# A change to a kernel

A Trainium2 kernel in raw Bass. Each change is traced through the code before it is run; then its result is given, and at the end why.

## The inputs

From the reference program:

~~~python
D_MODEL = 1024
BATCH = 1
SEQ = 256
DEPTH = 2
GRID_W = 64
CTX_LEN = 256
EPS = 1e-6
F32 = jnp.float32
MLA_HEADS = 4
MLA_Q_RANK = 256
MLA_KV_RANK = 128
MLA_NOPE = 64
MLA_ROPE = 32
MLA_V = 64
MLA_QK = MLA_NOPE + MLA_ROPE
Q_BLOCK = 128
ROPE_BASE = 10000.0
HG_HEADS = 4
HG_DK = 64
HG_DV = 64
ML_HEADS = 4
ML_DK = 64
ML_DV = 64
RT_HEADS = 4
RT_DK = 64
RT_DV = 64
CHUNK = 64
N_BRANCH = 4
BRANCH_W = 256
D_FF = 4 * D_MODEL
IN_SIZES = (
    MLA_Q_RANK, MLA_KV_RANK, MLA_ROPE,
    HG_HEADS * HG_DK, HG_HEADS * HG_DV, HG_HEADS * HG_DK, HG_HEADS * HG_DK, HG_HEADS * HG_DV,
    ML_HEADS * ML_DK, ML_HEADS * ML_DK, ML_HEADS * ML_DV, ML_HEADS * ML_DV, 4 * ML_HEADS,
    RT_HEADS * RT_DK, RT_HEADS * RT_DK, RT_HEADS * RT_DV, RT_HEADS * RT_DV,
    N_BRANCH * D_MODEL,
)
IN_WIDTH = sum(IN_SIZES)
kernel_name = 'hybrid_mla_hgrn2_mlstm_retention_dit'
~~~

The reference program's inputs, by name, type and shape:

~~~text
x: float32 [1, 256, 1024]
c: float32 [1, 1024]
ctx: float32 [1, 256, 1024]
c_ctx: float32 [1024]
w_mod: float32 [2, 1024, 6144]
b_mod: float32 [2, 6144]
norm1_g: float32 [2, 1024]
norm2_g: float32 [2, 1024]
w_in: float32 [2, 1024, 7856]
mla_qa_g: float32 [2, 256]
mla_kva_g: float32 [2, 128]
w_uq: float32 [2, 256, 384]
w_ukv: float32 [2, 128, 512]
mla_qn_g: float32 [2, 96]
mla_kn_g: float32 [2, 96]
hg_lb_raw: float32 [2, 256]
hg_norm_g: float32 [2, 64]
ml_gate_b: float32 [2, 16]
ml_norm_g: float32 [2, 64]
rt_decay_logit: float32 [2, 2, 4]
rt_norm_g: float32 [2, 64]
w_branch: float32 [2, 4, 256, 1024]
w_out: float32 [2, 1024, 1024]
w_ff1: float32 [2, 1024, 4096]
w_ff2: float32 [2, 4096, 1024]
~~~

## The kernel

This version passes the check below. Parts that the changes do not touch are left out, as marked.

~~~python
from contextlib import ExitStack
import concourse.bass as bass
from concourse import mybir
ALU = mybir.AluOpType
ACT = mybir.ActivationFunctionType
F32 = mybir.dt.float32
F32R = mybir.dt.float32r
BF16 = mybir.dt.bfloat16
U16 = mybir.dt.uint16
AX_X = mybir.AxisListType.X
P = 128
D = 1024
KD = D // P
LAT = 256
T = 512
DEPTH = 2
HEADS = 4
HD = 64
# ... lines 19 to 23 left out
MERGES = [(l, n, m) for l in range(DEPTH) for n in (2 - 1, 2, 3, 0) for m in range(KD)]
SLOTS = 3
SLOT = KD * 256 + 2 * 256
# ... lines 27 to 40 left out
class Signal:
    def __init__(self, sem, reached):
        self.sem, self.reached, self.count, self.events = sem, reached, 0, {}
    def up(self, event):
        self.count += 1
        self.events[event] = self.count
        return self.sem, 1
    def at(self, event):
        return self.sem, self.reached.get(event, 1)
def extra(l, stage, i):
# ... lines 51 to 71 stand in the diff
ML_FILL = (5, 6, 7)
def rt_fill(l, n):
    return (n,) if l == 0 else (2 * n, 2 * n + 1)
PARTED = [("in", n) for n in ("hff", "hfb", "hv", "hg", "mq", "mk", "mv", "mo", "rq", "rk", "rv", "rg")]
PARTED += [("gate", HG, j) for j in range(4)] + [("in", "kv"), ("in", "ql")]
PARTED += [("gate", n, j) for n in (ML, RT, MLA) for j in range(4)] + [("out", b) for b in range(4)]
VALUES = ("hv", "mv", "rv")
FF_STEPS = 4 * KD
def part_key(l, part):
    return (part[0], l) + part[1:]
def part_product(l, part):
    kind, j = part[0], part[-1]
    if kind == "in":
        return j, l, 3 if j in VALUES else 1
    return ("wo", l, 2 * j + 1) if kind == "out" else ("gt", l, part[1], 2 * j + 1)
# ... lines 87 to 93 left out
def ff_block(l, f):
    half, i = divmod(f, 2 * KD)
    return ("ff1", l, KD * half + i) if i < KD else ("ff2", l, i - KD, half)
# ... lines 97 to 101 left out
def weight_plan():
    plan = []
# ... lines 104 to 133 left out
def build(nc, io, reached):
    with ExitStack() as ctx:
        def sb(name, cols, dt=F32):
            return ctx.enter_context(nc.sbuf_tensor(name, [P, cols], dt))
        signals = {}
# ... lines 139 to 145 stand in the diff
        par = sb("par", 2 * NPAR)
        SQ = sb("SQ", 2 * T)[:, :].rearrange("p (a t) -> p a t", a=2)
        RS = sb("RS", 2 * T)[:, :].rearrange("p (a t) -> p a t", a=2)
        SG = sb("SG", 3 * T)[:, :].rearrange("p (a t) -> p a t", a=3)
        zero4 = sb("zero4", 4)[:, :]
        aroot = sb("aroot", 8 + 32)
        bsum = sb("bsum", 16)[:, :].rearrange("p (g x) -> p g x", g=2)
        broot = sb("broot", 16)[:, :].rearrange("p (g x) -> p g x", g=2)
        asum = sb("asum", 16)[:, :].rearrange("p (g x) -> p g x", g=2)
        lden = sb("lden", 16)
        cs = sb("cs", KD * 2)
        wide = sb("wide", KD * 46)[:, :].rearrange("p (k c) -> p k c", k=KD)
        mrow = sb("mrow", 256)[:, :]
        modt = sb("modt", 2 * 96)
        coef = sb("coef", 2 * 32)
# ... lines 161 to 171 stand in the diff
        OUT = OUT[:, :].rearrange("p (n j t) -> p n j t", n=2, j=2)
        PS = [ctx.enter_context(nc.psum_tensor(f"ps{b}", [P, T], F32)) for b in range(ROTATING + 2)]
        def unit(i, n=1):
            return arena[:, i * T:(i + n) * T]
        def tab(name, rows=P):
            a, b = TF[name]
            return tf[0:rows, a:b]
# ... lines 179 to 181 left out
        def prm(l, name, rows=P):
            a, b = PAR[name]
            return par[0:rows, l * NPAR + a:l * NPAR + b]
        csv = cs[:, :].rearrange("p (k s) -> p k s", k=KD)
        modv = modt[:, :].rearrange("p (l m s) -> p l m s", l=2, m=48)
        coefv = coef[:, :].rearrange("p (l w k s) -> p l w k s", l=2, w=2, k=KD)
# ... lines 188 to 191 left out
        def part(i, n):
# ... lines 193 to 214 left out
        LATE = unit(0, 4).rearrange("p (h t) -> p h t", h=HEADS)
# ... lines 216 to 219 left out
        PT = [unit(20, n).rearrange("p (h c t) -> p h c t", h=HEADS, c=n) for n in (4, 2)]
# ... lines 221 to 255 left out
        ACOS, ASIN = unit(27)[0:QK, 0:LAT], unit(27)[0:QK, LAT:T]
        AQL = unit(22, 2).rearrange("p (j t) -> p j t", j=2)
        AKV = unit(24)
        AV = unit(25, 2).rearrange("p (s f) -> p s f", s=4)
        AQ = unit(28, 4).rearrange("p (h t) -> p h t", h=HEADS)
        AK = unit(32, 4).rearrange("p (h t) -> p h t", h=HEADS)
        AP_ = [unit(36 + i) for i in range(4)]
        APT = [unit(i, 2).rearrange("p (s t) -> p s t", s=4) for i in (40, 42, 13, 15)]
        product = signal("product")
        loaded = [signal(f"loaded{i}") for i in range(SLOTS)]
        s_const = signal("constants_loaded")
        s_input = [signal(f"input_loaded{i}") for i in range(2)]
        s_masks = signal("masks_loaded")
        s_first = [signal(f"first_modulation_loaded{i}") for i in range(2 * FIRST)]
        s_rtab = signal("retention_tables_loaded")
# ... lines 271 to 276 stand in the diff
        s_nrm = signal("normed")
        s_h = signal("mixer_input")
        s_pa = signal("projected_scalar")
        s_pv = signal("projected_vector")
        s_hd = signal("hgrn_decayed")
# ... lines 282 to 310 left out
        plan = weight_plan()
        place = {key: n for n, key in enumerate(plan)}
        blocks_last = reached.get("block_last", {})
        new_last = {}
        frees = reached.get("frees", {})
        new_frees = {}
        banks = reached.get("banks", {})
# ... lines 318 to 325 stand in the diff
                return [(0, KD * (b - a), io["w_in"][l, :, KD * a:KD * b])] + last
            if kind == "gate":
                n, j = key[2], key[3]
                a = KD * (GATES0 + n * D + j * 256)
                return [(0, 2048, io["w_in"][l, :, a:a + 2048]),
                        (2048, 2560, io["w_branch"][l, :, (4 * n + j) * 512:(4 * n + j + 1) * 512])]
            if kind == "up":
                return [(0, 768, io["w_uq"][l]), (768, 1280, io["w_ukv"][l])]
            if kind == "out":
                return [(0, 2048, io["w_out"][l, :, key[2] * 2048:(key[2] + 1) * 2048])]
            if kind == "ff1":
                return [(0, 2048, io["w_ff1"][l, :, key[2] * 2048:(key[2] + 1) * 2048])]
            n = 2 * key[2] + key[3]
            return [(0, 2048, io["w_ff2"][l, :, n * 2048:(n + 1) * 2048])]
        slot_count = [0] * SLOTS
        ready = []
        for n, key in enumerate(plan):
            slot_count[n % SLOTS] += 16 * len(sources(key))
            ready.append(slot_count[n % SLOTS])
        def weights(pe, key, cols=None):
            n = place[key]
            pe.wait_ge(loaded[n % SLOTS].sem, ready[n])
            return ring[:, (n % SLOTS) * SLOT:(n % SLOTS + 1) * SLOT]
        FW, BW = slice(0, 64), slice(64, P)
# ... lines 350 to 362 left out
        def _(pe):
            turn = [0]
            holder = {}
            def bank(name, fixed=None):
                b = ROTATING + fixed if fixed is not None else turn[0] % ROTATING
                turn[0] += fixed is None
                before = holder.get(b)
# ... lines 370 to 381 left out
            def split(l, part):
                kind, c = part[0], 256
# ... lines 384 to 387 left out
            def parted(key, l, part, j, x_hi, x_lo, n, first=None, m=P):
# ... lines 389 to 391 left out
                for k in range(KD):
                    if j == 0 and k % 4 == 0:
                        pe.wait_ge(*s_ml.at(("w", l, part, k // 4)))
# ... lines 395 to 444 left out
            def modulation(key):
                pack = pack_of(key)
                i = key[2] - pack[1]
                w = weights(pe, key)[:, 0:2048].rearrange("p (k c) -> p k c", k=KD)
                ps = bank(("mrow", pack), fixed=1) if i == 0 else PS[ROTATING + 1]
                modulate_rows(ps, w, i, i == 0, key == pack_end(pack)).then_inc(*product.up(key))
                new_last[key] = key
            def modulation_columns(pack):
                n = pack[2]
                pe.wait_ge(*s_row.at(("row", pack)))
                ps = bank(("mcol", pack))
                for j in range(2):
                    last = pe.matmul(ps[:, j * 2 * n:(j + 1) * 2 * n], mrow[:, j * P:(j + 1) * P], tab("sel")[:, 0:2 * n],
                                     start=True, stop=True)
                last.then_inc(*product.up(("mcol", pack)))
            def first_rows(i):
                if i == 0:
                    pe.wait_ge(*s_sil.at("wide"))
                ps = bank(("mrow", i), fixed=-2 + i % 2)
                for x in range(2):
                    pe.wait_ge(s_first[2 * i + x].sem, 16)
# ... lines 466 to 498 left out
            def norm_sum(l, w):
                n = T if (w == 0 or l == 0) else LAT
                if l == 0 and w == 0:
                    ps = bank(("ss", l, w, 0), fixed=0)
                    pe.wait_ge(*s_sum.at(("sum", l, w, KD - 1)))
# ... lines 504 to 508 left out
                pe.wait_ge(*s_sum.at(("sum", l, w, KD - 2)))
# ... lines 510 to 616 left out
            def hgrn_values(l):
# ... lines 618 to 621 left out
                for j in range(2):
                    ps = bank(("o", HG, l, j), fixed=j)
                    for i in range(2 * rounds):
# ... lines 625 to 634 left out
                        blocks = [(PT[l][:, :, i, :], i), (XP1[:, :, other * P:(other + 1) * P], other)]
# ... lines 636 to 654 left out
            def mlstm_rows(l):
                pe.wait_ge(*s_lv.at(("before", l, 1, 3)))
# ... lines 657 to 688 left out
            def mlstm(l):
                nt = T if l == 0 else LAT
                pe.wait_ge(*s_lv.at(("rows", l)))
# ... lines 692 to 707 left out
            def mlstm_values(l, h):
                for d in range(2):
                    ps = bank(("lo", l, h, d))
                    pe.wait_ge(*s_lv.at(("prob", l, h, d)))
                    for g in range(2 if l == 0 else 1):
                        for i in range(2):
                            own = [s for s in range(2) if (s <= i if d == 0 else s >= i)]
                            blocks = [(4 + s if g else s, 2 * g + s) for s in own]
# ... lines 716 to 892 left out
            pe.wait_ge(s_const.sem, 16 * CONSTS)
            for l in range(DEPTH):
# ... lines 895 to 899 left out
                first_products(l)
                def fill(tiles):
                    for name, j in tiles:
                        proj(l, name, j)
                        if j == (1 if name in VALUES else 0):
# ... lines 905 to 912 stand in the diff
                for L in LEVELS:
                    hgrn_level(l, L)
                    fill(FILL[L])
                hgrn_cross(l)
                fill(FILL[128])
# ... lines 918 to 923 left out
                if l == 0:
                    modulation_columns(PACKS[0])
# ... lines 926 to 959 left out
                for b in range(4):
                    for j in range(2):
                        parted(("wo", l, 2 * b + j), l, ("out", b), j, A_HI, A_LO, nt,
                               "a" if b + j == 0 else None)
                        if l == 0 and b + j == 0:
                            modulation_columns(PACKS[2])
                    new_last[("out", l, b)] = ("wo", l, 2 * b + 1)
                norm_sum(l, 1)
                ff_first(l)
# ... lines 969 to 978 stand in the diff
                key = plan[n]
                if n >= SLOTS and blocks_last:
# ... lines 981 to 986 stand in the diff
                    sp.dma_start(ring[:, base + a:base + b], src).then_inc(loaded[n % SLOTS].sem, 16)
            sp.dma_start(csv, io["c"]).then_inc(s_const.sem, 16)
            sp.dma_start(par[:, :], io["params"]).then_inc(s_const.sem, 16)
            sp.dma_start(tf[:, :], io["tables"]).then_inc(s_const.sem, 16)
            for i in range(2):
                sp.dma_start(X[:, 4 * i:4 * i + 4], io["x"][:, 4 * i:4 * i + 4]).then_inc(s_input[i].sem, 16)
# ... lines 993 to 999 stand in the diff
            load_first(1)
            load_first(2)
            load_first(3)
            load(2)
            sp.dma_start(tb[:, :], io["tables16"]).then_inc(s_masks.sem, 16)
            for n in range(3, len(plan)):
                load(n)
                if plan[n][0] == "gate" and plan[n][2:] == (HG, 1):
                    l = plan[n][1]
# ... lines 1009 to 1014 stand in the diff
                        sp.dma_start(io["spill"][:, ks], X[:, ks, 0:LAT]).then_inc(s_spill[i].sem, 16)
                if plan[n][0] == "gate" and plan[n][2:] == (RT, 2):
                    l = plan[n][1]
                    sp.wait_ge(*s_og.at(("og", RT, l, 1)))
                    if l:
                        for i in range(2):
                            sp.wait_ge(s_spill[i].sem, 16)
                    sp.dma_start(XR[:, :, 0:LAT] if l else XR, io["spill"] if l else io["x"]).then_inc(s_xr.sem, 16)
                if plan[n][0] == "up":
                    sp.wait_ge(*s_og.at(("og", HG, plan[n][1], 1)))
                    sp.dma_start(unit(27)[0:QK], io["tables_mla"]).then_inc(s_atab.sem, 16)
            sp.wait_ge(*s_x.at(("x", DEPTH - 1, 1, KD - 1)))
            sp.dma_start(io["out"], X[:, :, 0:LAT]).then_inc(s_out.sem, 16)
            sp.wait_ge(s_out.sem, 16)
        @block.scalar
        def _(act):
            def square(l, w, k):
                n = T if (w == 0 or l == 0) else LAT
                if l == 0 and w == 0 and k % 4 == 0:
                    act.wait_ge(s_input[k // 4].sem, 16)
# ... lines 1035 to 1046 left out
            def norm(l, w):
# ... lines 1048 to 1063 left out
                for s in range(1 if l == 0 and w == 0 else n // LAT):
# ... lines 1065 to 1070 left out
                    act.activation(r, r, ACT.Exp, scale=-0.5).then_inc(*s_sq.up(("rt", l, w, s)))
# ... lines 1072 to 1076 left out
                for k in range(KD):
                    for s in range(n // LAT):
# ... lines 1079 to 1082 left out
                        a = slice(s * LAT, (s + 1) * LAT)
# ... lines 1084 to 1087 left out
                    if l == 0 and w == 0 and k % 2 == 0 and k // 2 + 1 < FIRST:
                        first_rows(k // 2 + 1)
            def first_rows(i):
                ps = read(act, ("mrow", i))
                freed(("mrow", i), "modulation_rows", ("row", i))
                if i >= 2:
# ... lines 1094 to 1099 stand in the diff
                    act.wait_ge(*product.at(("mcol", PACKS[PACKS.index(pack) - 1])))
                freed(("mrow", pack), "modulation_rows", ("row", pack))
                act.activation(mrow, PS[ROTATING + 1][:, 0:256], ACT.Copy).then_inc(*s_row.up(("row", pack)))
            def part_high(l, part):
# ... lines 1104 to 1109 stand in the diff
                h = KD * (b - a) // 2
                for x in range(2):
                    act.activation(hi[:, h * x:h * (x + 1)], raw[:, h * x:h * (x + 1)], ACT.Copy)\
                        .then_inc(*s_mh.up(("w", l, part, x)))
            def hgrn_halves(l):
                act.wait_ge(*s_hp.at(("pt", l, 32, 1, 1 - l)))
                for j in range(2 if l == 0 else 1):
                    for d, (rows, t) in enumerate(((FW, BW), (BW, FW))):
                        ps = read(act, ("hl", l, 64, d, j))
                        freed(("hl", l, 64, d, j), "hgrn_cross", ("x64", l, d, j))
                        o = PT[l][rows].rearrange("p h c t -> p (h c) t")[:, 8 * j:8 * j + 8, t]
                        act.activation(o, ps[rows, :].rearrange("p (x t) -> p x t", x=8), ACT.Copy)\
                            .then_inc(*s_hx.up(("x64", l, d, j)))
            def gate_high(l):
                raw = weights(act, ("in", l, "mo"))[:, 2048:2048 + KD * 16].rearrange("p (k c) -> p k c", k=KD)
# ... lines 1125 to 1129 left out
            def merged_high(l, ks):
                nt = T if l == 0 else LAT
                for k in ks:
                    act.wait_ge(*s_ma.at(("acc", l, MLA, k)))
                    act.activation(A_HI[:, k, 0:nt], ACC[:, k, 0:nt], ACT.Copy, scale=0.5).then_inc(*s_mh.up(("a", l, k)))
            def split_high(l, f):
                if f == 2:
                    act.wait_ge(*product.at(("wo", l, 5)))
# ... lines 1138 to 1203 left out
            def branch_features(n, l):
# ... lines 1205 to 1216 left out
                for j in range(2):
                    act.wait_ge(*s_oa.at(("oln", n, l, j)))
                    act.activation(RS[:, j, 0:nt], RS[:, j, 0:nt], ACT.Exp, scale=-0.5).then_inc(*s_oa.up(("ort", n, l, j)))
            def branch_tokens(l):
                rounds = range(2 if l == 0 else 1)
                act.wait_ge(*s_lp.at(("add", l, HEADS - 1)))
                for g in rounds:
                    src = LOT[:, 2 * g:2 * g + 2, :, :].rearrange("p s h f -> p (s h f)")
                    act.activation(SQ[:, g, :], src, ACT.Square).then_inc(*s_oa.up(("osq", ML, l, g)))
# ... lines 1226 to 1228 left out
                for g in rounds:
                    act.wait_ge(*s_ov.at(("sum", ML, l, g)))
                    act.activation(broot[:, g, :], bsum[:, g, :], ACT.Sqrt, bias=tab("eps"), scale=1.0 / HD)\
                        .then_inc(*s_oa.up(("ort", ML, l, g)))
            def merge(l, n, ms=range(KD)):
                nt = T if l == 0 else LAT
                for m in ms:
# ... lines 1236 to 1240 left out
                    if i >= 3:
                        before = MERGES[i - 3]
                        act.wait_ge(*(s_mv.at(("mp", *before)) if before[1] == HG else s_ma.at(("acc", *before))))
                    act.activation(SG[:, i % 3, 0:nt], ps[:, 0:nt], ACT.Tanh, scale=0.5).then_inc(*s_sg.up(("sg", l, n, m)))
                    if n == MLA and m >= 2:
                        merged_high(l, [m - 2])
            def log_sigmoid_parts(a, b, src):
                act.activation(a, src, ACT.Abs).then_inc(*s_la.up(("ls", "abs", act_step[0])))
                act.wait_ge(*s_la.at(("ls", "abs", act_step[0])))
                act.activation(a, a, ACT.Exp, scale=-1.0).then_inc(*s_la.up(("ls", "exp", act_step[0])))
# ... lines 1251 to 1267 left out
            def mlstm(l):
# ... lines 1269 to 1272 left out
                act.activation(EMT[:, 0:nt // P, :], ps[:, 0:nt // 2].rearrange("p (s g) -> p s g", g=64), ACT.Exp,
                               scale=-1.0).then_inc(*s_la.up(("em", l)))
# ... lines 1275 to 1285 left out
            def retention_decay(l, h):
                if h == 0:
                    act.wait_ge(s_rtab.sem, 16 * (l + 1))
                    act.wait_ge(*s_rv.at(("lgam", l)))
                for d, (far, e) in enumerate(((RADF, RD[h]), (RADB, RDB))):
                    if h and d:
                        act.wait_ge(*s_rp.at(("d", l, h - 1)))
                    act.activation(e, far, ACT.Exp, scale=lgam(l, d, h)).then_inc(*s_ra.up(("e", l, h, d)))
            def mla_keys(l):
# ... lines 1295 to 1298 left out
                act.activation(SQ[:, 0, :], ps[:, :], ACT.Square).then_inc(*s_aa.up(("kvsq", l)))
# ... lines 1300 to 1325 left out
            def mla_head_norms(l):
# ... lines 1327 to 1341 left out
                for x in range(2):
# ... lines 1343 to 1352 left out
                    for h in range(HEADS):
                        r = AP_[h][0:QK, 0:n]
                        act.wait_ge(*s_aa.at(("hln", l, x, h)))
                        act.activation(r, r, ACT.Exp, scale=-0.5).then_inc(*s_aa.up(("hrt", l, x, h)))
                merge(l, ML, [4])
            def mla_exp(l, h, g, n):
                w = T if g == 0 else LAT
                for i in range(2):
# ... lines 1361 to 1366 left out
                    act.activation(AP_[c][:, 0:w], ps[:, 0:w], ACT.Exp, bias=sm[:, 52 + c:53 + c], scale=QK ** -0.5,
                                   accum_out=asum[:, g, 4 * i + h:4 * i + h + 1]).then_inc(*s_aa.up(("exp", l, h, g, i)))
# ... lines 1369 to 1379 left out
            act.wait_ge(s_const.sem, 16 * CONSTS)
            act.wait_ge(*s_mod.at("zero"))
            act.activation(wide[:, :, 14:16], csv, ACT.Silu).then_inc(*s_sil.up("wide"))
            act.wait_ge(*s_mod.at("lbdiff"))
            act.activation(lbt[:, 4:8], lbt[:, 0:4], ACT.Sigmoid).then_inc(*s_sil.up("lb"))
            retention_decays()
            for l in range(DEPTH):
                nt = T if l == 0 else LAT
                norm(l, 0)
                part_high(l, ("in", "hq"))
                for name in ("hff", "hfb", "hq"):
                    for j in range(2):
                        evac(l, name, j)
                    if name == "hfb":
# ... lines 1394 to 1401 stand in the diff
                    evac(l, "hg", j)
                part_high(l, ("in", "mk"))
                for j in range(2):
                    evac(l, "mq", j)
                part_high(l, ("in", "mv"))
# ... lines 1407 to 1450 left out
                if l == 0:
                    modulation_rows(PACKS[2])
# ... lines 1453 to 1455 left out
                for f in range(FF_STEPS):
                    first = ff_block(l, f)[0] == "ff1"
                    if first:
                        hidden(l, 2 * ff_block(l, f)[2])
                    m = f - 3 * KD
                    if m > 0 and l + 1 < DEPTH:
                        square(l + 1, 0, m - 1)
                    if 0 < f and f + 2 < FF_STEPS:
# ... lines 1464 to 1471 stand in the diff
                n = T if (w == 0 or l == 0) else LAT
                if l == 0 and w == 0:
                    for k in range(1, KD):
                        sum_square(l, w, k)
                    for i in range(2):
                        dve.wait_ge(s_input[i].sem, 16)
# ... lines 1478 to 1480 left out
                raw = NR if w else ACC
# ... lines 1482 to 1499 left out
            def input_low(l, w, k):
# ... lines 1501 to 1503 left out
                if l and not w:
                    dve.wait_ge(s_spill[k // 6].sem, 16)
# ... lines 1506 to 1511 left out
            def sum_square(l, w, k):
                n = T if (w == 0 or l == 0) else LAT
                dve.wait_ge(*s_sq.at(("sq", l, w, k)))
                if k > 1:
                    dve.wait_ge(*s_sum.at(("sum", l, w, k - 1)))
                dve.tensor_tensor(ACC[:, 0, 0:n], ACC[:, 0, 0:n], ACC[:, k, 0:n], ALU.add)\
                    .then_inc(*s_sum.up(("sum", l, w, k)))
            def part_low(l, part):
# ... lines 1520 to 1524 left out
                for x in range(2):
                    c = slice(h * x, h * (x + 1))
                    dve.wait_ge(*s_mh.at(("w", l, part, x)))
                    dve.tensor_tensor(lo[:, c], raw[:, c], hi[:, c], ALU.subtract).then_inc(*s_ml.up(("w", l, part, x)))
# ... lines 1529 to 1555 left out
            def first_modulation(i):
                ps = read(dve, ("mcol", i))
                freed(("mcol", i), "modulation", ("first", i))
                m = modv[:, 0, 0:16, :].rearrange("p (x q j) s -> p q j x s", x=2, q=FIRST)[:, i]
                b = prm(0, "bmod")[:, 0:16].rearrange("p (x q j) -> p q j x", x=2, q=FIRST)[:, i]
                dve.tensor_tensor(m, ps[:, 0:8].rearrange("p (j x s) -> p j x s", j=2, x=2),
                                  b.unsqueeze(3).broadcast_to([P, 2, 2, 2]), ALU.add).then_inc(*s_mod.up(("first", i)))
                dve.wait_ge(*s_mod.at(("first", i)))
                k = slice(2 * i, 2 * i + 2)
                dve.scalar_tensor_tensor(out=coefv[:, 0, 0, k], in0=modv[:, 0, 8 + 2 * i:10 + 2 * i, :], scalar=1.0,
# ... lines 1566 to 1571 stand in the diff
                freed(("mcol", pack), "modulation", pack)
                m = slice(2 * b, 2 * b + 2 * n)
                dve.tensor_tensor(modv[:, l, m, :].rearrange("p (x j) s -> p j x s", j=2),
                                  ps[:, 0:4 * n].rearrange("p (j x s) -> p j x s", j=2, x=n),
                                  prm(l, "bmod")[:, m].rearrange("p (x j) -> p j x", j=2).unsqueeze(3).broadcast_to([P, 2, n, 2]),
                                  ALU.add).then_inc(*s_mod.up(pack))
                for w, scale in ((0, 4), (1, 16)):
                    if (l or w) and b <= scale < b + n:
                        dve.wait_ge(*s_mod.at(pack))
                        if pack[1] + n < scale + 4:
                            continue
                        dve.scalar_tensor_tensor(out=coefv[:, l, w], in0=modv[:, l, 24 * w + 8:24 * w + 16, :], scalar=1.0,
                                                 in1=prm(l, ("g1", "g2")[w]).unsqueeze(2).broadcast_to([P, KD, 2]),
                                                 op0=ALU.add, op1=ALU.mult).then_inc(*s_mod.up(("coef", l, w)))
                        dve.wait_ge(*s_mod.at(("coef", l, w)))
# ... lines 1587 to 1618 left out
            def hgrn_place(l, L):
                if L == 0:
                    if l == 0:
                        dve.wait_ge(s_masks.sem, 16)
# ... lines 1623 to 1645 left out
            def hgrn_decay0(l):
# ... lines 1647 to 1651 left out
                for queries, r, side in ((LATE, FW, "late"), (EARLY, BW, "early")):
                    q = queries[r, :, 0:nt]
                    dve.tensor_tensor(q, q, FT[r, :, 0:nt], ALU.mult).then_inc(*s_hd.up((side, l, 1)))
            def scale(tile, rows, t0, t1, L):
# ... lines 1656 to 1663 left out
            def gate_product(l, L):
# ... lines 1665 to 1668 left out
                dve.tensor_tensor(F_AT[2 * L], f[:, :, :, 0], f[:, :, :, 1], ALU.mult).then_inc(*s_hd.up(("gate", l, 2 * L)))
            def decay(l, L):
# ... lines 1671 to 1673 left out
                for tile, side in ((LATE, "late"), (EARLY, "early")):
                    dve.wait_ge(*s_hd.at((side, l, L)))
                    rows = slice(0, P) if l == 0 or L < 128 else FW if tile is LATE else BW
                    scale(tile, rows, 0, T if l == 0 else LAT, L).then_inc(*s_hd.up((side, l, 2 * L) if l == 0 or L < 128 else
                                                                                   ("lat" + side, l, 2 * L)))
            def context_decay(l, L):
                for tile, side, rows in ((LATE, "late", BW), (EARLY, "early", FW)):
                    if L > 1:
                        dve.wait_ge(*s_hd.at(("ctx" + side, l, L)))
                    scale(tile, rows, LAT, T, L).then_inc(*s_hd.up(("ctx" + side if L < 128 else side, l, 2 * L)))
# ... lines 1684 to 1700 left out
            def branch_tokens(l):
                rounds = range(2 if l == 0 else 1)
                for g in rounds:
                    dve.wait_ge(*s_oa.at(("osq", ML, l, g)))
                    dve.tensor_reduce(bsum[:, g, :], SQ[:, g, :].rearrange("p (x f) -> p x f", f=HD), AX_X, ALU.add)\
                        .then_inc(*s_ov.up(("sum", ML, l, g)))
# ... lines 1707 to 1740 left out
            def mlstm_gates(l):
# ... lines 1742 to 1752 left out
                for d, seq in ((0, (2, 3, 0, 1)), (1, (3, 2, 1, 0))):
                    dve.wait_ge(*s_lv.at(("logf", l)))
                    last = dve.tensor_copy(lbefore[:, seq[1], d, :], logf[:, seq[0], d, :])
                    for i in (1, 2):
                        last.then_inc(*s_lv.up(("before", l, d, i)))
                        dve.wait_ge(*s_lv.at(("before", l, d, i)))
                        last = dve.tensor_tensor(lbefore[:, seq[i + 1], d, :], lbefore[:, seq[i], d, :],
                                                 logf[:, seq[i], d, :], ALU.add)
                    last.then_inc(*s_lv.up(("before", l, d, 3)))
# ... lines 1762 to 1770 left out
            def mlstm_rows(l):
                rows = slice(0, 64)
# ... lines 1773 to 1775 left out
                dve.tensor_copy(SQ[rows, 0, :], ps[rows, :]).then_inc(*s_lv.up(("grow", l)))
                dve.wait_ge(*s_lv.at(("grow", l)))
                dve.memset(RS[rows, 0, :], 0.0).then_inc(*s_lv.up(("mz", l)))
# ... lines 1779 to 1789 left out
                dve.tensor_tensor(RS[rows, 1, :], ps[rows, :], RS[rows, 0, :], ALU.add).then_inc(*s_lv.up(("rows", l)))
# ... lines 1791 to 1816 left out
            def mlstm_out(l, h):
                n = 4 if l == 0 else 2
                for d in range(2):
# ... lines 1820 to 1834 left out
                    else:
                        if h >= 2:
                            dve.wait_ge(*s_lp.at(("add", l, h - 2)))
# ... lines 1838 to 1846 left out
            def retention_turn(l):
                for x, src in enumerate((RQ, RK)):
                    ps = read(dve, ("rr", l, x))
                    freed(("rr", l, x), "retention_vector", ("sin", l, x))
                    dve.wait_ge(s_rtab.sem, 16 * (l + 1))
                    tmp = unit(20).rearrange("p (j t) -> p j t", j=2)
                    v = src[:, :, 0:LAT]
                    dve.tensor_tensor(tmp, ps[:, :].rearrange("p (j t) -> p j t", j=2),
                                      RSIN.unsqueeze(1).broadcast_to([P, 2, LAT]), ALU.mult).then_inc(*s_rv.up(("sin", l, x)))
# ... lines 1856 to 1858 left out
                    dve.tensor_tensor(v, v, tmp, ALU.add).then_inc(*s_rv.up(("rot", l, x)))
                    dve.wait_ge(*s_rv.at(("rot", l, x)))
            def retention_probs(l, j):
                for b in range(3 if l == 0 else 2):
                    for h in (2 * j, 2 * j + 1):
# ... lines 1864 to 1867 left out
                        dve.scalar_tensor_tensor(out=RPTS[h][b], in0=ps[:, :], scalar=HD ** -0.5,
                                                 in1=RD[h][:, 512 * (b % 2):512 * (b % 2) + 512],
                                                 op0=ALU.mult, op1=ALU.mult).then_inc(*s_rv.up(("prob", l, h, b)))
# ... lines 1871 to 1880 left out
            def mla_latents(l):
# ... lines 1882 to 1891 left out
                dve.scalar_tensor_tensor(out=AKV, in0=AKV, scalar=prm(l, "kva"), in1=ps[:, :],
                                         op0=ALU.mult, op1=ALU.mult).then_inc(*s_av.up(("kvn", l)))
# ... lines 1894 to 1911 left out
            def mla_head_norms(l):
                nt = T if l == 0 else LAT
                merge(l, ML, [2, 3])
                for x in range(2):
                    src = (AQ, AK)[x]
                    n = nt if x == 0 else T
                    for h in range(HEADS):
                        dve.wait_ge(*s_aa.at(("hrt", l, x, h)))
                        dve.scalar_tensor_tensor(out=src[0:QK, h, 0:n], in0=src[0:QK, h, 0:n],
                                                 scalar=prm(l, ("qn", "kn")[x], QK), in1=AP_[h][0:QK, 0:n],
                                                 op0=ALU.mult, op1=ALU.mult).then_inc(*s_av.up(("hn", l, x, h)))
                merge(l, ML, [4])
            def mla_turn(l, x, j):
# ... lines 1925 to 1927 left out
                dve.wait_ge(s_atab.sem, 16 * (l + 1))
# ... lines 1929 to 1936 left out
                dve.tensor_tensor(v, v, tmp, ALU.add).then_inc(*s_av.up(("rope", l, x, j)))
# ... lines 1938 to 1947 left out
            def residual(l, product_key, event):
                nt = T if l == 0 else LAT
                _, _, w, m = event
# ... lines 1951 to 1966 left out
            dve.memset(zero4, 0.0).then_inc(*s_mod.up("zero"))
            dve.wait_ge(s_const.sem, 16 * CONSTS)
            dve.wait_ge(*s_mod.at("zero"))
            dve.tensor_tensor(lbt[:, 0:4], prm(1, "lb"), prm(0, "lb"), ALU.subtract).then_inc(*s_mod.up("lbdiff"))
            for l in range(DEPTH):
                dve.tensor_copy(sm[:, 8 * l:8 * l + 8], prm(l, "dec")).then_inc(*s_rv.up(("deccopy", l)))
            dve.wait_ge(*s_sil.at("lb"))
            dve.tensor_scalar(lbt[:, 8:12], zero4, -1.0, 1.0, ALU.mult, ALU.add)
            dve.tensor_scalar(lbt[:, 12:16], lbt[:, 4:8], -1.0, 1.0, ALU.mult, ALU.add).then_inc(*s_mod.up("oml"))
            dve.wait_ge(*s_mod.at("oml"))
            for l in range(DEPTH):
                nt = T if l == 0 else LAT
                norm(l, 0)
                if l == 0:
                    retention_decays()
                part_low(l, ("in", "hq"))
                if l:
                    hgrn_gates(l, "hff", EARLY, FW)
# ... lines 1985 to 1991 stand in the diff
                hgrn_place(l, 0)
                hgrn_decay0(l)
                part_low(l, ("in", "mq"))
                for L in LEVELS:
                    gate_product(l, L)
# ... lines 1997 to 2051 left out
                for m in range(KD):
                    if m in (0, 2, 4):
                        part_low(l, ("out", 1 + m // 2))
                    if m == 0:
                        dve.wait_ge(s_xr.sem, 16 * (l + 1))
# ... lines 2057 to 2069 left out
                for f in range(FF_STEPS):
                    kind, _, b, *half = ff_block(l, f)
                    if kind == "ff1":
# ... lines 2073 to 2075 left out
                    if kind == "ff1":
                        hidden(l, 2 * b + 1)
                    else:
                        if f == FF_STEPS - 1 and l + 1 < DEPTH:
                            part_low(l + 1, ("in", "hff"))
                            part_low(l + 1, ("in", "hfb"))
                        if half[0]:
                            dve.wait_ge(*s_x.at(("half", l, 1, b)))
                        if half[0] and b == KD - 1 and l + 1 < DEPTH:
                            sum_square(l + 1, 0, b - 1)
# ... lines 2086 to 2093 stand in the diff
                nt = T if l == 0 else LAT
                for m in ms:
                    pool.wait_ge(*s_mv.at(("mp", l, n, m)))
                    before = MERGES[MERGES.index((l, n, m)) - KD]
                    if before[1] != HG:
                        pool.wait_ge(*s_ma.at(("acc", *before)))
                    pool.tensor_tensor(ACC[:, m, 0:nt], ACC[:, m, 0:nt], SG[:, MERGES.index((l, n, m)) % 3, 0:nt], ALU.add)\
                        .then_inc(*s_ma.up(("acc", l, n, m)))
            def hidden(l, m):
# ... lines 2103 to 2107 left out
                pool.tensor_tensor(SG[:, m % 3, 0:nt], r, r, ALU.mult).then_inc(*s_fp.up(("sq", l, m)))
            def mlstm(l):
                for h in range(HEADS):
                    for d in range(2):
                        pool.wait_ge(*s_la.at(("exp", l, h, d)))
                        m = tabb(("mf", "mb")[d]).rearrange("p (s t) -> p s t", s=2)
                        parts = (0, 4) if l == 0 else (0,)
# ... lines 2115 to 2121 left out
            def add(l, h):
# ... lines 2123 to 2125 left out
                pool.tensor_tensor(o, o, LTMP[:, h % 2, 0:n * HD].rearrange("p (s f) -> p s f", f=HD), ALU.add)\
                    .then_inc(*s_lp.up(("add", l, h)))
            def retention_decay(l, h):
# ... lines 2129 to 2133 left out
                pool.tensor_tensor(RD[h], RD[h], RDB, ALU.add).then_inc(*s_rp.up(("d", l, h)))
            pool.wait_ge(s_masks.sem, 16)
# ... lines 2136 to 2199 left out
def kernel(x, c, ctx, c_ctx, w_mod, b_mod, norm1_g, norm2_g, w_in, mla_qa_g, mla_kva_g, w_uq, w_ukv,
# ... lines 2201 to 2207 left out
    def blocks(w, kt, spans):
        w = np.asarray(w).reshape(kt, P, -1)
        return np.concatenate([w[:, :, a:b].transpose(1, 0, 2).reshape(P, -1) for a, b in spans], 1)
    def even(n, w=256):
        return [(a, a + w) for a in range(0, n, w)]
    def layers(f):
        return np.ascontiguousarray(np.stack([f(l) for l in range(DEPTH)]))
# ... lines 2215 to 2217 left out
    for l in range(DEPTH):
# ... lines 2219 to 2224 left out
        def both(v):
            return np.tile(np.asarray(v).reshape(-1, HD).T, (2, 1))
        put("g1", cols(norm1_g[l]))
        put("g2", cols(norm2_g[l]))
        put("bmod", cols(b_mod[l]))
        put("qa", cols(mla_qa_g[l]))
        put("kva", cols(mla_kva_g[l]))
        put("qn", np.asarray(mla_qn_g[l])[:, None])
        put("kn", np.asarray(mla_kn_g[l])[:, None])
# ... lines 2234 to 2236 left out
        put("lb", both(hg_lb_raw[l]))
        put("gb", np.tile(np.asarray(ml_gate_b[l])[None], (P, 1)))
        put("dec", np.tile(np.asarray(rt_decay_logit[l]).reshape(1, 8), (P, 1)))
    tokens = np.concatenate([np.asarray(x)[0], np.asarray(ctx)[0]], 0)
    arrays = {
# ... lines 2242 to 2248 stand in the diff
        "w_branch": layers(lambda l: np.concatenate([blocks(w_branch[l][n], 2, even(D)) for n in range(4)], 1)),
        "w_out": layers(lambda l: blocks(w_out[l], KD, even(D))),
        "w_ff1": layers(lambda l: blocks(w_ff1[l], KD, even(4 * D))),
        "w_ff2": layers(lambda l: np.concatenate(
            [blocks(np.asarray(w_ff2[l])[b * 2048:(b + 1) * 2048], 16, [(m * P, (m + 1) * P)])
# ... lines 2254 to 2257 left out
    def program(reached):
        nc = bacc.Bacc("TRN2", target_bir_lowering=False, num_devices=1, dynamic_dma_scratch_size=1024)
        io = {n: nc.dram_tensor(f"in_{n}", a.shape, mb.dt.from_np(a.dtype), kind="ExternalInput").ap()
              for n, a in arrays.items()}
        io["out"] = nc.dram_tensor("out_0", (P, KD, LAT), mb.dt.float32, kind="ExternalOutput").ap()
        io["spill"] = nc.dram_tensor("spilled_rows", (P, KD, LAT), mb.dt.float32, kind="Internal").ap()
# ... lines 2264 to 2271 left out
~~~

## The check

Each version is built for the chip and then run in the instruction-level simulator with its race detector on. The run must end, and the outputs must be finite and agree with the reference within bounds. A version can fail by a data race, a semaphore race, a deadlock, NaN or inf, wrong values, a read of memory that it has not written, or a refusal by the build. The simulator fills memory that was never written with NaN and refuses most reads of bytes that still belong to an earlier tile. The race detector takes semaphore waits and drains, with what follows from them, as order. Queue order serves between TensorE's matmuls and transposes, except in the row-tile case below; on another engine it does not order a compute instruction's write after an earlier compute instruction's read, whatever the distance. It also counts as data races, when nothing orders them, two engines on one PSUM bank and 32-partition quadrant, reads included; two matmuls from different row tiles of one tiling mode into one bank and quadrant; and two Pool instructions in which different Q7 cores both read or both write the same 16 partitions, the cores being counted from each operand's start partition. A wait on an engine's compute instruction covers its earlier compute instructions. Most reads of SBUF or PSUM bytes last written under another tensor's name are refused, padding included.

## Change 1, to the kernel above

~~~diff
--- before.py
+++ after.py
@@ -51,21 +51,23 @@
     if l:
         return []
     if stage == "ff":
-        j = i - 4 - (i - 4) // 7
-        return [("mod", 0, 20 + i)] if i < 4 else [("mod", 1, j)] if (i - 4) % 7 != 6 else []
+        return [("mod",) + DOTS[i]] if i < len(DOTS) else []
     if stage == "in":
         return [("mod", 0, 8 + IN_EXTRA.index(i))] if i in IN_EXTRA else []
     n, j = i
     return [("mod", 0, {HG: 12, MLA: 16}[n] + j)] if n in (HG, MLA) else []
 IN_EXTRA = ("hq", "hv", "rq", "rk")
-PACKS = [(0, 8, 4), (0, 12, 4), (0, 16, 4), (0, 20, 4), (1, 0, 8), (1, 8, 8), (1, 16, 8)]
+PACKS = [(0, 8, 4), (0, 12, 4), (0, 16, 4)]
+DOTS = [(0, b) for b in range(20, 24)] + [(1, b) for b in range(24)]
+SUMS = {(0, 23): (0, 20, 4), (1, 7): (1, 0, 8), (1, 15): (1, 8, 8), (1, 23): (1, 16, 8)}
+def dot_sides(l, b):
+    return 2 if l == 0 or b < 8 else 1
 def pack_of(key):
     _, l, b = key
     return next(p for p in PACKS if p[0] == l and p[1] <= b < p[1] + p[2])
 def pack_end(pack):
     l, b, n = pack
     return "mod", l, b + n - 1
-FF_PACKS = {4: PACKS[3], 13: PACKS[4], 22: PACKS[5]}
 FIRST = 4
 FIRST_TILES = [(name, j) for name in ("hff", "hfb") for j in range(2)]
 HG_FILL = [(2, 3), (4, 5), (6,), (7,)]
@@ -139,7 +141,7 @@
         def signal(name):
             signals[name] = Signal(ctx.enter_context(nc.semaphore(name)), reached.get(name, {}))
             return signals[name]
-        whi = [sb(f"whi{i}", KD * 256, F32R)[:, :] for i in range(2)]
+        whi = [sb("whi0", KD * 256, F32R)[:, :]]
         tf = sb("tf", NTF)
         tb = sb("tb", NTB, BF16)
         pair_mask = tb[:, TB["pair"][0]:TB["pair"][1]].bitcast(U16)
@@ -161,11 +163,14 @@
         lbt = sb("lbt", 16)
         small = sb("small", 256)
         sm = sb("sm", 64)
+        dotted = SQ.rearrange("p a t -> p (a t)")
         with ExitStack() as shared:
-            H, OUT, ACC, arena, X, ring = [shared.enter_context(nc.sbuf_tensor(name, [P, units * T], F32))
+            H, OUT, ACC, arena, X, ring, crow = [shared.enter_context(nc.sbuf_tensor(name, [P, units * T], F32))
                                   for name, units in (("H", KD), ("OUT", 4), ("ACC", KD), ("arena", 45), ("X", KD),
-                                                      ("ring", SLOTS * SLOT // T))]
-        parts = ctx.enter_context(nc.sbuf_tensor("parts", [P, (3 * KD + 4 + 45 + SLOTS * SLOT // T) * T], F32R))
+                                                      ("ring", SLOTS * SLOT // T), ("crow", 4))]
+        parts = ctx.enter_context(nc.sbuf_tensor("parts", [P, (3 * KD + 4 + 45 + SLOTS * SLOT // T + 4) * T], F32R))
+        whi.append(parts[:, 88 * T:92 * T])
+        crow = crow[:, :].rearrange("p (s k) -> p s k", s=2)
         X = X[:, :].rearrange("p (k t) -> p k t", k=KD)
         H = H[:, :].rearrange("p (k t) -> p k t", k=KD)
         ACC = ACC[:, :].rearrange("p (k t) -> p k t", k=KD)
@@ -271,6 +276,8 @@
         s_atab = signal("mla_tables_loaded")
         s_row = signal("modulation_rows")
         s_mod = signal("modulation")
+        s_crow = signal("condition_rows_loaded")
+        s_dot = signal("modulation_products")
         s_sil = signal("conditions")
         s_sq = signal("squares")
         s_sum = signal("squares_summed")
@@ -318,8 +325,11 @@
         new_banks = {}
         def sources(key):
             kind, l = key[0], key[1]
+            if kind == "mod" and key[1:] in DOTS:
+                n = DOTS.index(key[1:])
+                return [(0, 2048, io["w_mod_rows"][:, n * 2048:(n + 1) * 2048])]
             if kind == "mod":
-                return [(0, 2048, io["w_mod"][l, :, key[2] * 2048:(key[2] + 1) * 2048])]
+                return [(0, 2048, io["w_mod"][:, key[2] * 2048:(key[2] + 1) * 2048])]
             if kind == "in":
                 a, b = IN_COLS[key[2]]
                 last = [(2048, 2048 + KD * 16, io["w_in"][l, :, KD * b:KD * (b + 16)])] if key[2] == "mo" else []
@@ -905,8 +915,6 @@
                             for key in extra(l, "in", name):
                                 modulation(key)
                 fill([("hq", 0), ("hq", 1)])
-                if l:
-                    modulation_columns(PACKS[6])
                 fill([("hv", j) for j in range(4)])
                 hgrn_self(l)
                 fill(FILL[0])
@@ -969,10 +977,6 @@
                 for f in range(1, FF_STEPS):
                     if f > 1:
                         ff_multiply(l, f)
-                    if f - 1 in FF_PACKS and l == 0:
-                        modulation_columns(FF_PACKS[f - 1])
-                    for key in extra(l, "ff", f - 1) if f else []:
-                        modulation(key)
         @block.sync
         def _(sp):
             def load(n):
@@ -981,6 +985,8 @@
                     last = blocks_last[plan[n - SLOTS]]
                     before = plan[n - SLOTS]
                     user = s_wlo if before[0] in ("ff1", "ff2") and last[0] in range(DEPTH) else product
+                    if before[0] == "mod" and before[1:] in DOTS:
+                        user = s_dot
                     sp.wait_ge(*user.at(last))
                 base = (n % SLOTS) * SLOT
                 for a, b, src in sources(key):
@@ -993,7 +999,7 @@
             def load_first(i):
                 for x in range(2):
                     a = (i + FIRST * x) * 2048
-                    sp.dma_start(unit(4 * (2 * i + x), 4), io["w_mod"][0, :, a:a + 2048]).then_inc(s_first[2 * i + x].sem, 16)
+                    sp.dma_start(unit(4 * (2 * i + x), 4), io["w_mod"][:, a:a + 2048]).then_inc(s_first[2 * i + x].sem, 16)
             load_first(0)
             load(0)
             load(1)
@@ -1009,6 +1015,9 @@
                     sp.wait_ge(*product.at(("o", HG, l, 1)))
                     sp.wait_ge(*s_hd.at(("early", l, 256)))
                     sp.dma_start(RTAB, io["tables_rt"]).then_inc(s_rtab.sem, 16)
+                if plan[n] == ff_block(0, 2):
+                    sp.wait_ge(*product.at(("wo", 0, KD - 1)))
+                    sp.dma_start(crow, io["c_rows"]).then_inc(s_crow.sem, 16)
                 if plan[n] == ("in", 1, "hq"):
                     for i, ks in enumerate((slice(0, 6), slice(6, KD))):
                         sp.wait_ge(*s_x.at(("x", 0, 1, ks.stop - 1)))
@@ -1094,6 +1103,9 @@
                     act.wait_ge(*product.at(("mcol", i - 2)))
                 act.activation(SQ[:, 0, 256 * (i % 2):256 * (i % 2) + 256], ps[:, 0:256], ACT.Copy)\
                     .then_inc(*s_row.up(("row", i)))
+            def condition_rows():
+                act.wait_ge(s_crow.sem, 16)
+                act.activation(crow, crow, ACT.Silu).then_inc(*s_sil.up("rows"))
             def modulation_rows(pack):
                 act.wait_ge(*product.at(pack_end(pack)))
                 if PACKS.index(pack):
@@ -1104,6 +1116,8 @@
                 before = before_part(l, part) if part in PARTED else None
                 if before:
                     act.wait_ge(*product.at(before))
+                if (l, part) == (1, PARTED[1]):
+                    act.wait_ge(*s_dot.at(("mod",) + DOTS[-1]))
                 raw = weights(act, part_key(l, part))
                 hi = high_of(part)
                 a, b = IN_COLS[part[1]] if part[0] == "in" else (0, 256)
@@ -1394,8 +1408,6 @@
                         act.preload_act_table(ACT.Silu)
                     if name == "hff":
                         part_high(l, ("in", "hv"))
-                        if l:
-                            modulation_rows(PACKS[6])
                 part_high(l, ("in", "hg"))
                 part_high(l, ("in", "mq"))
                 for j in range(2):
@@ -1464,8 +1476,8 @@
                         split_high(l, f + 2)
                     if first:
                         hidden(l, 2 * ff_block(l, f)[2] + 1)
-                    if f in FF_PACKS and l == 0:
-                        modulation_rows(FF_PACKS[f])
+                    if l == 0 and f == 0:
+                        condition_rows()
         @block.vector
         def _(dve):
             def norm(l, w):
@@ -1566,6 +1578,42 @@
                                          in1=prm(0, "g1")[:, k].unsqueeze(2).broadcast_to([P, 2, 2]),
                                          op0=ALU.add, op1=ALU.mult).then_inc(*s_mod.up(("coef", 0, 0, i)))
                 dve.wait_ge(*s_mod.at(("coef", 0, 0, i)))
+            def dot(key):
+                _, l, b = key
+                if (l, b) == DOTS[0]:
+                    dve.wait_ge(*s_sil.at("rows"))
+                w = weights(dve, key)[:, 0:2048].rearrange("p (j k) -> p j k", j=2)
+                sides = dot_sides(l, b)
+                for j in range(2):
+                    for s in range(sides):
+                        if s + 1 < sides and (l, b, j) != DOTS[0] + (0,):
+                            dve.wait_ge(*s_dot.at(("scratch", l, b, 0) if j else
+                                                  ("scratch",) + DOTS[DOTS.index((l, b)) - 1] + (1,)))
+                        last = dve.scalar_tensor_tensor(out=w[:, j, :] if s + 1 == sides else dotted,
+                                                        in0=w[:, j, :], scalar=1.0, in1=crow[:, s, :],
+                                                        op0=ALU.mult, op1=ALU.mult,
+                                                        accum_out=modv[:, l, 2 * b + j, s:s + 1])
+                        if s + 1 < sides:
+                            last.then_inc(*s_dot.up(("scratch", l, b, j)))
+                last.then_inc(*s_dot.up(key))
+                new_last[key] = key
+                if (l, b) in SUMS:
+                    dot_sums(*SUMS[l, b])
+            def dot_sums(l, b, n):
+                sides = dot_sides(l, b)
+                dve.wait_ge(*s_dot.at(("mod", l, b + n - 1)))
+                m = slice(2 * b, 2 * b + 2 * n)
+                dve.tensor_tensor(modv[:, l, m, 0:sides], modv[:, l, m, 0:sides],
+                                  prm(l, "bmod")[:, m].unsqueeze(2).broadcast_to([P, 2 * n, sides]), ALU.add)\
+                    .then_inc(*s_mod.up(("sum", l, b)))
+                dve.wait_ge(*s_mod.at(("sum", l, b)))
+                for w, scale in ((0, 4), (1, 16)):
+                    if l and b <= scale < b + n:
+                        dve.scalar_tensor_tensor(out=coefv[:, l, w, :, 0:sides],
+                                                 in0=modv[:, l, 24 * w + 8:24 * w + 16, 0:sides], scalar=1.0,
+                                                 in1=prm(l, ("g1", "g2")[w]).unsqueeze(2).broadcast_to([P, KD, sides]),
+                                                 op0=ALU.add, op1=ALU.mult).then_inc(*s_mod.up(("coef", l, w)))
+                        dve.wait_ge(*s_mod.at(("coef", l, w)))
             def modulation(pack):
                 l, b, n = pack
                 ps = read(dve, ("mcol", pack))
@@ -1985,7 +2033,6 @@
                 part_low(l, ("in", "hv"))
                 if l:
                     hgrn_gates(l, "hfb", LATE, BW)
-                    modulation(PACKS[6])
                 part_low(l, ("in", "hg"))
                 for j in range(4):
                     evac(l, "hv", j)
@@ -2086,8 +2133,8 @@
                         residual(l, ("f2", l, b, half[0]), (("half", "x")[half[0]], l, 1, b))
                         if half[0] and 1 < b < KD - 1 and l + 1 < DEPTH:
                             sum_square(l + 1, 0, b - 1)
-                    if f - 1 in FF_PACKS and l == 0:
-                        modulation(FF_PACKS[f - 1])
+                    for key in extra(l, "ff", f - 1) if f else []:
+                        dot(key)
         @block.gpsimd
         def _(pool):
             def merge(l, n, ms=range(KD)):
@@ -2242,7 +2289,11 @@
         "x": np.ascontiguousarray(tokens.T.reshape(KD, P, T).transpose(1, 0, 2)),
         "c": np.ascontiguousarray(np.stack([np.asarray(c)[0], np.asarray(c_ctx)], -1).reshape(KD, P, 2).transpose(1, 0, 2)),
         "params": params,
-        "w_mod": layers(lambda l: blocks(w_mod[l], KD, even(6 * D))),
+        "w_mod": np.ascontiguousarray(blocks(np.asarray(w_mod[0])[:, 0:20 * 256], KD, even(20 * 256))),
+        "w_mod_rows": np.ascontiguousarray(np.concatenate(
+            [np.asarray(w_mod[l])[:, b * 256:(b + 1) * 256].T.reshape(2, P, D).transpose(1, 0, 2).reshape(P, -1)
+             for l, b in DOTS], 1)),
+        "c_rows": np.ascontiguousarray(np.tile(np.stack([np.asarray(c)[0], np.asarray(c_ctx)])[None], (P, 1, 1))),
         "w_in": layers(lambda l: blocks(w_in[l], KD, spans)),
         "w_uq": layers(lambda l: blocks(w_uq[l], 2, [(0, HEADS * QK)])),
         "w_ukv": layers(lambda l: np.asarray(w_ukv[l])),
~~~

### Trace

1. Hunks in order.
 - `extra`, `PACKS`, `DOTS`, `SUMS`: 28 modulation blocks of the "ff" stage leave TensorE; three packs stay.
 - `whi`: the second half becomes `parts[:, 88 * T:92 * T]`, sharing bytes with the new `crow`; `dotted` is a view of SQ.
 - New signals `s_crow`, `s_dot`; `sources` gains `w_mod_rows`.
 - PE loses `modulation_columns(PACKS[6])` and the ff modulations.
 - SP: slot release through `s_dot`, a smaller `w_mod`, a DMA of `c_rows` into `crow`.
 - ACT: `condition_rows`, a wait in `part_high`, and `modulation_rows` calls for the old packs removed.
 - DVE: `dot`, `dot_sums`; `modulation(...)` calls removed.
 - Host arrays `w_mod`, `w_mod_rows`, `c_rows`.

2. Indices. `DOTS` has 4 + 24 = 28 entries. The DVE loop runs f = 0..31 and calls `extra(l, "ff", f - 1)` for f - 1 = 0..30, so all 28 are met in layer 0 and none in layer 1 (`if l: return []`). The remaining packs cover (0, 8..19), and `FIRST` covers 0..7; `w_mod` now holds 20 blocks of layer 0. The numbers agree.

3. Do `crow` and `whi[1]` occupy the right bytes? Shared tensors: H 8, OUT 4, ACC 8, arena 45, X 8, ring 3*2560/512 = 15, total 88 units; `crow` takes 88..91. `parts` has 24 + 4 + 45 + 15 + 4 = 92 units. The slice is 2048 columns = KD*256, as before. Space: one 8 KiB half is removed and 8 KiB of `crow` added, so there is no net growth.

4. Is `crow` loaded while `whi[1]` is still being read? SP does `sp.wait_ge(*product.at(("wo", 0, KD - 1)))`, the last product of the parted "out" weights of layer 0 (2*3+1 = 7). The DVE subtraction that reads `hi` comes before that product through `s_ml`. ACT then waits `s_crow.sem` at 16, writes Silu under the name `crow`, and DVE waits `s_sil.at("rows")`. Both `crow` writers use its own name.

5. Is `whi[1]` rewritten too early in layer 1? `part_high` waits `s_dot.at(("mod",) + DOTS[-1])` for `PARTED[1]` = ("in", "hfb"). The body of `high_of` is left out; a two-way alternation over PARTED puts "hfb" on the second half and "out" 3 (index 33) there too. The waits fit that reading.

6. Can the `crow` DMA deadlock with the slots? It follows `load(n)` for `ff_block(0, 2)`. If that slot's former key were DOTS[0], the load would wait on a dot that needs `crow`. PE's former consumption was extra(0) before multiply 2, suggesting ff0, ff1, mod0, ff2, in which case ff2 replaces ff0. `weight_plan` is left out, so nothing is charged here.

7. Slot release: `new_last[key] = key`, `last.then_inc(*s_dot.up(key))`, and SP waits `s_dot.at(last)`. The final DVE instruction of the block carries the increment, and it covers the earlier ones. The next ring DMA is ordered after the reads and the in-place writes.

8. `dot`, first trip: key ("mod", 0, 20), sides = 2. j = 0, s = 0: the wait is skipped for DOTS[0]. The instruction reads `w[:, 0, :]` and `crow[:, 0, :]`, writes `dotted` and modv column 40 side 0, then increments scratch. j = 0, s = 1: `s + 1 < sides` is 2 < 2, false, so no wait is issued. This instruction has `out=w[:, j, :] if s + 1 == sides else dotted`, so it writes `w[:, 0, :]`.

 Question: what orders this write after the s = 0 instruction's read of the same 4 KiB per partition? The scratch increment exists, but its first waiter is j = 1, s = 0 (`("scratch", l, b, 0) if j`), which is later in the queue than the write. No drain or other wait stands between the two. By the check, queue order on VectorE does not order a write after an earlier read. The Trainium skill's VectorE page says the DRAIN is a start-to-start gap and not a visibility fence, so it supplies no closing fact. The pair is unordered.

 The s = 1 instruction's own read of `w[:, 0, :]` is elementwise within one instruction and is not the issue.

9. j = 1: s = 0 waits scratch (l, b, 0), which protects `dotted` from its earlier write and covers j = 0, s = 0 but not j = 0, s = 1. s = 1 writes `w[:, 1, :]` right after s = 0 read it, again without a wait. A middle trip, (1, 4), is the same with the previous block's scratch. At (1, 8) and later sides = 1: a single instruction reads and writes the slot in place, with no earlier reader in the block. So the conflict occurs in the 12 two-sided blocks, twice each.

10. `dotted` in SQ: earlier ACT and PE users precede through wo 7, `s_crow` and ACT's queue before `s_sil` "rows". Successive scratch writes are each separated by a scratch wait. Later SQ users lie beyond the last two-sided block; ACT's hfb wait on `s_dot` covers those after it.

11. `dot_sums`: waits the key of the block's end, adds the bias in place, then waits `("sum", l, b)`. For (0, 20..23) the gate columns 40..47 are finished by f = 4. Layer 1: (1, 0, 8) gives the w = 0 coefficient with both sides; (1, 16, 8) contains 16 and gives w = 1 with one side, enough for LAT. Values look right: `w_mod_rows` holds 2 rows of 1024 per partition, matching `rearrange("p (j k) -> p j k", j=2)`, and `c_rows` is [P, 2, 1024].

12. Operand legality: all inputs are fp32 SBUF on 128 partitions starting at 0, and `accum_out` is a [P, 1] column. Nothing printed refuses it.

13. Weighing. The conflict of step 8 holds on every schedule, since both instructions are in one fixed DVE stream with no wait between them. The plan order of step 6 is only an unseen possibility. The forecast is a data race on the ring slot of ("mod", 0, 20), between the s = 0 read and the s = 1 in-place write.

Verdict before the run: it fails with a data race (chance of passing: 12 in 100).

### Result

The version passed the check. It also gave the right result on a Trainium2 chip.

## Why change 1 passed

A near version failed with a data race:

~~~text
RaceCondition: Single-core race (core 0)
WRITE(ring) without proper synchronization with prior op READ(parts) which is PE instruction #6744, but this WRITE is only synchronized with PE instructions through #6741. The current op is SDMA packets on HWDGE queue of SP (qSPDynamicHW) engines 0,1,2,3,4,5,6,7,8,9,10,11,12,13,14,15 (#202 on engine 0).
Prior Instruction I-7950 :  PE Matmult out=[dt.float32@ps4_set:[[512, 128], [1, 256]]] in=[dt.float32r@parts_set+22528:[[47104, 128], [1, 256]], dt.float32r@parts_set+42496:[[47104, 128], [1, 128]]] start_tensor_calc=False stop_tensor_calc=False tile_size=(128, 128) tile_position=(0, 0) 
[cut]
~~~

From that version to this one:

~~~diff
--- before.py
+++ after.py
@@ -986,5 +986,5 @@
                     before = plan[n - SLOTS]
                     user = s_wlo if before[0] in ("ff1", "ff2") and last[0] in range(DEPTH) else product
-                    if before[1:] in DOTS:
+                    if before[0] == "mod" and before[1:] in DOTS:
                         user = s_dot
                     sp.wait_ge(*user.at(last))
~~~

Slot release is where the near version broke. A slot's next DMA must wait for its former block's last use. `if before[0] == "mod" and before[1:] in DOTS:` sends only modulation blocks to `s_dot`, where `last.then_inc(*s_dot.up(key))` follows the reads and in-place writes.

The near version tested `before[1:] in DOTS` alone. `DOTS` holds (1, 0) to (1, 23), so ("out", 1, b) and ("ff1", 1, f) match too. `Signal.at` uses `self.reached.get(event, 1)`; those blocks' last events are not `s_dot` events, so the wait asks for 1, already reached in layer 0.

The message agrees. `parts` column 42496 is 5120 past the ring's start (73 * 512 = 37376), the base of slot 2. A 256-column layer 1 matmul, #6744, still read it; the DMA was synchronized only through #6741. Which block it was is not named: likely an "out" or "ff1" block of layer 1.

The pair feared in step 8, a read by s = 0 and an in-place write by s = 1, was accepted by the checker, and the chip result was right. Why is not shown; the s = 1 instruction reads and overwrites in place exactly the view `w[:, j, :]` that s = 0 read.

The trace in hindsight. Step 8 went wrong. It called the pair "unordered" because "No drain or other wait stands between the two"; that much holds, but the forecast took from it that a data race must be reported. It cited the Trainium skill's DRAIN warning, which is about a read after a write. Steps 9 and 13 inherit the error; the count of 12 two-sided blocks is right.

Step 7 reached the release but checked only modulation keys. It never asked which other keys have a tail in `DOTS`; `("ff1", l, KD * half + i)` and the "out" keys show why `before[0] == "mod"` is needed.

To carry over. When a slot's release is switched to another semaphore by key, run every key kind through the test and look at what the wait asks for when the event is unknown. Before forecasting a report for two unwaited VectorE ops, note whether the later one overwrites in place exactly the view that both read, as in the pair accepted here.
